# A change to a kernel

A Trainium2 kernel in raw Bass. Each change is traced through the code before it is run; then its result is given, and at the end why.

## The inputs

From the reference program:

~~~python
D_MODEL = 1024
BATCH = 1
SEQ = 1024
DEPTH = 1
DEC_BATCH = 8
DEC_SEQ = 4
PAST_LEN = 512
PAGE_SIZE = 128
SSM_WIDTH = D_MODEL // 2
SSM_GROUP = 16
N_SSM_GROUPS = SSM_WIDTH // SSM_GROUP
SSM_STATE = 64
N_HEADS = 8
HEAD_DIM = 64
ATTN_WIDTH = N_HEADS * HEAD_DIM
N_IDX_HEADS = 8
IDX_DIM = 64
TOPK_MAX = 256
Q_BLOCK = 128
N_BUCKETS = 32
MAX_DISTANCE = 128
D_FF = 4 * D_MODEL
EPS = 1e-6
IN_SPLITS = (SSM_WIDTH, ATTN_WIDTH, ATTN_WIDTH, ATTN_WIDTH, N_IDX_HEADS * IDX_DIM, IDX_DIM, N_IDX_HEADS, D_MODEL, D_MODEL)
D_IN = SSM_WIDTH + 3 * ATTN_WIDTH + N_IDX_HEADS * IDX_DIM + IDX_DIM + N_IDX_HEADS + 2 * D_MODEL
kernel_name = 'hybrid_s5_dsa_gated_decode_step'
~~~

The reference program's inputs, by name, type and shape:

~~~text
x_prompt: float32 [1, 1024, 1024]
x_sample: float32 [8, 4, 1024]
cache_k: float32 [1, 40, 128, 8, 64]
cache_v: float32 [1, 40, 128, 8, 64]
cache_kidx: float32 [1, 40, 128, 64]
state_ssm_re: float32 [1, 8, 32, 64]
state_ssm_im: float32 [1, 8, 32, 64]
page_table: int32 [8, 4]
rel_bias: float32 [32, 8]
norm1_g: float32 [1, 1024]
w_in: float32 [1, 1024, 4680]
q_norm_g: float32 [1, 64]
k_norm_g: float32 [1, 64]
ssm_a_re: float32 [1, 32, 64]
ssm_a_im: float32 [1, 32, 64]
ssm_log_dt: float32 [1, 32]
ssm_b_re: float32 [1, 32, 64, 16]
ssm_b_im: float32 [1, 32, 64, 16]
ssm_c_re: float32 [1, 32, 16, 64]
ssm_c_im: float32 [1, 32, 16, 64]
ssm_d: float32 [1, 512]
w_glu: float32 [1, 512, 512]
w_ssm_out: float32 [1, 512, 1024]
w_attn_out: float32 [1, 512, 1024]
w_o: float32 [1, 1024, 1024]
norm2_g: float32 [1, 1024]
w_up: float32 [1, 1024, 4096]
w_down: float32 [1, 4096, 1024]
~~~

## The kernel

This version passes the check below. Parts that the changes do not touch are left out, as marked.

~~~python
import math
from contextlib import ExitStack
import numpy as np
import concourse.bass as bass
from concourse import mybir
P = 128
D = 1024
KD = D // P
SEQ = 1024
NB, NS = 8, 4
T = SEQ + NB * NS
NT = SEQ // P + 1
H, HD = 8, 64
# ... lines 14 to 17 left out
NC = SEQ // L
# ... lines 19 to 26 left out
TOPK, TOPKS = 256, LS // 4
# ... lines 28 to 30 left out
NEG = 1e38
HIDE = 1e30
FIRST = TOPK // P
# ... lines 34 to 66 left out
def hybrid_kernel(nc, a, outs):
# ... lines 68 to 70 left out
    def sem(name):
        return nc.alloc_semaphore(name=name)
# ... lines 73 to 81 left out
    def view(off, *dims):
        n = int(np.prod(dims))
        assert off + n <= WORDS
        views[0] += 1
        skip = off % 8
        x = nc.alloc_sbuf_tensor_at(f"view{views[0]}_at{off}", [P, skip + n], F32,
                                    offset=ARENA_AT + 4 * (off - skip))
        return shaped(x[:, skip:skip + n], dims)
# ... lines 90 to 130 left out
    S = view(31896, 2, GP, SC)
# ... lines 132 to 192 left out
    at = 0
    for i in range(FIRST, NT - 1):
# ... lines 195 to 198 left out
    def keys_of(i):
        return P * (i + 1) if i < NT - 1 else LS
    all_scores = view(SC_AT, SC_WORDS)
    def scores(i):
        return all_scores[0:tw(i), sc_off[i]:sc_off[i] + keys_of(i)]
# ... lines 204 to 215 left out
    R = view(50600, 2, SEQ)
# ... lines 217 to 229 left out
    UNITS = [(i, h) for i in range(FIRST, NT - 1) for h in range(H)]
    PAIRS = len(UNITS) // 2 + 1
    SAMPLE = PAIRS - 2
    V_STEPS = [(n, k) for n in range(1, NT) for k in range(KD)]
    V_OF_PAIR = []
    for pair in range(PAIRS):
# ... lines 236 to 247 left out
    with nc.Block() as block:
# ... lines 249 to 303 left out
        def _(sp):
# ... lines 305 to 377 left out
            for n in range(NT):
                if n == NT - 1:
# ... lines 380 to 383 left out
                    sp.wait_ge(unit_mm, 2 * PAIRS)
# ... lines 385 to 429 left out
        def _(act):
            def square(i):
                act.wait_ge(x_in[i % NX], 16 * (i // NX + 1))
                n = tw(i)
                nc.scalar.activation(psum[0:n, 6:8, :], xt[i % NX][0:n, :].rearrange("p (a b) -> p a b", b=512),
                                     ACT.Square, accum_out=ss[0:n, i:i + 1]).then_inc(sq_done, 1)
# ... lines 436 to 537 left out
            for g in range(NG):
                for half in range(2):
                    nc.scalar.activation(
                        qiS[HD * g:HD * (g + 1)].rearrange("p b (m h) t -> p h m b t", h=2)[:, half, :, BG * g:BG * (g + 1)],
                        qiT[64 * half:64 * half + 64, :, SEQ + NS * BG * g:SEQ + NS * BG * (g + 1)]
# ... lines 543 to 562 left out
            for pair in range(PAIRS):
                for odd in range(2):
# ... lines 565 to 567 left out
                    if pair == SAMPLE:
                        nc.scalar.activation(Rb[odd], row[:, 0:LS], ACT.Relu, scale=HD ** -0.5).then_inc(relu_done, 1)
# ... lines 570 to 573 left out
                    nk_ = keys_of(UNITS[p][0])
                    nc.scalar.activation(R[:, p % 2, 0:nk_], row[:, 0:nk_], ACT.Relu, scale=HD ** -0.5).then_inc(relu_done, 1)
# ... lines 576 to 581 left out
        def _(dve):
# ... lines 583 to 593 left out
            def scale(i):
# ... lines 595 to 610 left out
            scale(0)
            mean(1)
            dve.wait_ge(g1_in, 16)
            for i in range(NT):
                if i + 1 < NT:
                    scale(i + 1)
# ... lines 617 to 763 left out
            for u, (i, h) in enumerate(UNITS):
# ... lines 765 to 767 left out
                nk_ = keys_of(i)
                sc_, r, w = scores(i), R[:, u % 2, 0:nk_], wsc[:, i, h:h + 1]
                if h == 0:
                    if i == 5:
                        dve.wait_ge(kern_st, 32)
                    v.tensor_scalar(sc_[:, 0:nk_ - P], r[:, 0:nk_ - P], w, None, ALU.mult)
                    v.scalar_tensor_tensor(sc_[:, nk_ - P:nk_], r[:, nk_ - P:nk_], w, tri, ALU.mult,
# ... lines 775 to 783 left out
        def _(pe):
# ... lines 785 to 897 left out
                pe.wait_ge(q, 4)
            pe.wait_ge(kern_ev, 8)
            def prompt_units(p):
                i, h = UNITS[p]
                nk_ = keys_of(i)
                u = ring_of(p)
                if u >= 2:
                    pe.wait_ge(relu_done, u - 1)
                for n0 in range(0, nk_, 512):
                    n1 = min(nk_, n0 + 512)
                    for odd in range(2):
                        half = slice(64 * odd, 64 * odd + 64)
                        last = mm(psum[:, 2 * ((u + odd) % 3) + n0 // 512, 0:n1 - n0], qiT[half, h // 2, i * P:(i + 1) * P],
                                  kiT[half, n0:n1], start=True, stop=True)
                        if n1 == nk_:
                            last.then_inc(unit_mm, 1)
            def pages_T(n):
                if n % BG == 0:
                    pe.wait_ge(pg_in[n // BG], 16 * BG * NPG)
                if n >= 1:
                    pe.wait_ge(pT_ev, n)
                for j in range(NPG):
                    last = tr(psum[0:HD, 7, j * P:(j + 1) * P], pg[:, n, j, :], ident)
                last.then_inc(pT_done, 1)
            def sample_units():
                pe.wait_ge(pT_ev, NB)
                pe.wait_ge(qiS_done, 4)
                pe.wait_ge(relu_done, 2 * SAMPLE - 1)
                for g in range(NG):
                    half = slice(HD * g, HD * (g + 1))
                    place = 2 * ((2 * SAMPLE + g) % 3)
                    for s_ in range(BG):
                        mm(psum[HR * s_:HR * (s_ + 1), place, :], qiS[half, BG * g + s_].rearrange("p h t -> p (h t)"),
                           kbT[s_][half, :], start=True, stop=True, tile_position=(HD * g, HR * s_))
                    for s_ in range(BG):
                        at_ = SEQ + NS * (BG * g + s_)
                        last = mm(psum[HR * s_:HR * (s_ + 1), place + 1, 0:NS],
                                  qiS[half, BG * g + s_].rearrange("p h t -> p (h t)"), kiT[half, at_:at_ + NS],
                                  start=True, stop=True, tile_position=(HD * g, HR * s_))
                    last.then_inc(unit_mm, 1)
            def sample_sums():
                pe.wait_ge(sel_done, NB)
                pe.wait_ge(relu_done, 2 * SAMPLE + 2)
                for g in range(NG):
                    for n0, n1 in ((0, PAST), (PAST, LS)):
                        last = mm(psum[0:NB * NS, SUMS + n0 // PAST, 0:n1 - n0], wsel[:, g, :], Rb[g][:, n0:n1],
                                  start=(g == 0), stop=(g == NG - 1))
                last.then_inc(sacc_done, 1)
            for pair in range(PAIRS):
                if pair == SAMPLE:
                    sample_units()
                else:
                    prompt_units(2 * pair if pair < SAMPLE else 2 * pair - 2)
                if pair == PAIRS - 1:
                    sample_sums()
                for n, k in V_OF_PAIR[pair]:
                    project_v(n, k)
                if pair in PAGE_OF_PAIR:
                    pages_T(PAGE_OF_PAIR[pair])
    nc.clear_and_free_semaphores([
        *x_in, par_loaded, g1_in, ident_done, zeroed, sq_done, mean_done, root_done, x_scaled,
        xT_done, sc_done, h_hi_done, h_lo_done, par_T, c_T, c_ev, dt_done, act_par, par_ready, u_mm, u_ev, u_st,
        tabs, kern_mm, kern_ev, kern_st, bt_T, *bt_ev, relb_done, bias_mm, bias_ev, *bias_st, dve_chain,
        pt_in, *pg_in, wi_st, v_mm, v_out, *v_st,
        wcol_in, ki_st, mm_done, ev_done, kw_T, kw_ev, wsc_done, qiS_done, unit_mm, relu_done, acc_done, pT_done, pT_ev,
        sacc_done, sel_done])
    nc.all_engine_barrier()
    st_in = view(45304 + WC, 2, P)
    Uy = view(36568, G, YC)
    M = view(40952, G, P)
    turn = view(36568, 2, GP, NC)
    turn_t = [view(o, GP * (NC // 2)) for o in (40664, 41688)]
    rot = [view(40664 + GP // 2 * NC * n, GP // 2, NC) for n in range(4)]
    vst = view(45304, 2, WC)
    wglu = view(27288, 4, AW)
    sgl = view(29336, 2, TH)
    nrm = view(30360, 3, WC)
    sqb = view(31128, 2, WC)
    gst = view(45048, 2, TH)
# ... lines 977 to 983 stand in the diff
    ysG = (view_r("ys_hi", 6424, 4, T), view_r("ys_lo", 2200, 4, T))
    masks = view(50600, 2 * (SC_WORDS // 4)).bitcast(BF16)
    WIDE = NT - 3
    wide_masks = view(50600 + sc_off[WIDE] // 2, (keys_of(WIDE) + keys_of(WIDE + 1)) // 2)
    NTK = NT - FIRST
    bits = [small(NTK) for _ in range(2)]
    keep_b, thr_b = (x.bitcast(I32) for x in bits)
    thr_f = bits[1]
    cnt = small(NTK)
    kvec = small(NTK)
    need = small(NTK)
    allow = small(NTK)
    allow2 = small(NTK)
    nudge = small(NTK)
    ONE_ULP = 2.0 ** -24 * (1 + 2.0 ** -12)
    ACT_TILES = (3, 6, 7)
    ALONE = 3
    H4 = WC // HD
    msq = small(2, H4)
    tb_in = sem("tb_in")
    def mask_of(i):
        return masks[0:tw(i), sc_off[i]:sc_off[i] + keys_of(i)]
    def counting(i):
        return all_scores[0:tw(i), 0:keys_of(i)] if i >= WIDE else wide_masks[0:tw(i), 0:keys_of(i)]
    def rounds_by_v(n):
        return ALONE + max(0, (n - 1) // 2)
    def rounds_by_gate(j):
        if j < 6:
            return ALONE + 4 + (2 * j) // 3
        if j < 27:
            return SCAN_AT + (j - 6) // 2
        return min(32, SCAN_AT + 10 + (4 * (j - 27)) // 5)
    def skew(h, rows_, cols):
        return bass.AP(tensor=bias_dram.tensor, offset=h * P * 3 * P + P - 1, ap=[[3 * P - 1, rows_], [1, cols]])
    GJ = [(c, m, t3) for c in range(8) for m in range(2) for t3 in range(3)]
    QJ = [(which, c, i) for which in range(2) for c in range(2) for i in range(NT)]
    LJ = [(m, t3) for m in range(4) for t3 in range(3)]
    VA = 3
    S0 = VA
    I0 = S0 + len(VSETS)
    V0 = [n if n < VA else I0 + 1 + n - VA for n in range(NT)]
    G0 = I0 + 1 + NT - VA
    Y0 = G0 + len(GJ)
    Q0 = Y0 + len(VSETS)
    L0 = Q0 + len(QJ)
    BANKS = 6
    SCAN_AT = 11
    def k_stores(n, slot):
        return len([m for m in range(2 * NT, n) if m % 3 == slot])
    with nc.Block() as block:
        mm_done = sem("s3_mm")
        out_done = sem("s3_out")
        m_zero = sem("s3_m_zero")
        m_in = sem("s3_m_in")
        uy_in = sem("s3_uy_in")
        st_loaded = sem("s3_st_loaded")
        pool_chain = sem("s3_pool_chain")
        turned = sem("s3_turned")
        scanned = sem("s3_scanned")
        v_st = [sem("s3_v_st0"), sem("s3_v_st1")]
        g_st = [sem("s3_g_st0"), sem("s3_g_st1")]
        ys_st = [sem("s3_ys_st0"), sem("s3_ys_st1")]
        yt_in = [sem(f"s3_yt_in{m}") for m in range(4)]
        gelu_done = sem("s3_gelu")
        state_T = sem("s3_state_T")
        so_done = sem("s3_so")
        so_st = sem("s3_so_st")
        masked = sem("s3_masked")
        thr_done = sem("s3_thr")
        act_counted = sem("s3_act_counted")
        dve_chain = sem("s3_dve_chain")
        sq_done = sem("s3_sq")
        mean_done = sem("s3_mean")
        root_done = sem("s3_root")
        bank_free = sem("s3_bank_free")
        nrm_done = sem("s3_nrm")
        T_done = sem("s3_T")
        T_ev = sem("s3_T_ev")
        k_st = [sem(f"s3_k_st{q}") for q in range(3)]
# ... lines 1063 to 1066 left out
        def _(sp):
# ... lines 1068 to 1104 left out
            for h in range(H):
                sp.dma_start(Tb[:, h, :], skew(h, P, 2 * P)).then_inc(tb_in, 16)
# ... lines 1107 to 1172 left out
        def _(act):
            counted = [ALONE]
            def count_until(r_end):
                while counted[0] < r_end:
                    act.wait_ge(thr_done, counted[0] + 1)
                    for i in ACT_TILES:
                        j = i - FIRST
                        nc.scalar.activation(mask_of(i), scores(i), ACT.Sign, bias=thr_f[:, j:j + 1], scale=-1.0,
                                             accum_out=cnt[:, j:j + 1]).then_inc(act_counted, 1)
# ... lines 1182 to 1231 left out
            def evac_T(n):
                which, c, i = QJ[n]
                act.wait_ge(T_done, n + 1)
                nc.scalar.activation((qT, kT)[which][:, 2 * c:2 * c + 2, i * P:i * P + tw(i)],
                                     psum[:, 6 + n % 2, 0:2 * P].rearrange("p (m t) -> p m t", t=P)[:, :, 0:tw(i)],
                                     ACT.Copy, scale=1.0 if which else HD ** -0.5).then_inc(T_ev, 1)
            for n, (which, c, i) in enumerate(QJ):
# ... lines 1239 to 1249 left out
                if n in (2 * NT, 2 * NT + 6):
                    for mm_ in range(n // (2 * NT + 6) * 2, n // (2 * NT + 6) * 2 + 2):
                        act.wait_ge(yt_in[mm_], 16)
                        nc.scalar.activation(y2[:, mm_, 0:SEQ].rearrange("p (c t) -> p t c", t=L), Yt[:, mm_, :, 0:NC],
                                             ACT.Gelu_apprx_tanh).then_inc(gelu_done, 1)
                        nc.scalar.activation(y2[:, mm_, SEQ:T].rearrange("p (b t) -> p t b", t=NS), Yt[:, mm_, 0:NS, NC + 1:YC],
# ... lines 1256 to 1358 left out
        def _(dve):
# ... lines 1360 to 1368 left out
            tiles = list(range(FIRST, NT))
# ... lines 1370 to 1372 left out
            for j, i in enumerate(tiles):
                k_ = TOPK if i < NT - 1 else TOPKS
                v.memset(allow[:, j:j + 1], float(keys_of(i) - k_))
                link(v.memset(allow2[:, j:j + 1], float(keys_of(i) - (2 * k_ if i in ACT_TILES else k_))))
            link(v.tensor_copy(allow_p, allow2))
            link(v.tensor_copy(r8_p, r8))
            def count(op, of):
                for j, i in enumerate(tiles):
                    if i in of:
                        ins = v.tensor_scalar(mask_of(i), scores(i), thr_f[0:tw(i), j:j + 1], None, op, ALU.add,
                                              accum_out=cnt[0:tw(i), j:j + 1])
# ... lines 1384 to 1431 left out
                if r < ALONE:
                    link(count(ALU.is_lt, tiles))
                    link(v.tensor_tensor(cnt if r == 0 else keep_b, cnt, allow, ALU.is_le))
                else:
                    link(count(ALU.is_lt, [i for i in tiles if i not in ACT_TILES]))
                    dve.wait_ge(act_counted, len(ACT_TILES) * (r - ALONE + 1))
                    link(v.tensor_tensor(keep_b, cnt, allow_p, ALU.is_le))
                if r == 0:
                    link(v.tensor_scalar(base_p, cnt, -1.0, None, ALU.add))
                else:
                    link(v.scalar_tensor_tensor(base_p, keep_b, bit, base_p, ALU.logical_shift_left, ALU.bitwise_xor))
            link(v.tensor_copy(thr_b, base_p))
            link(count(ALU.is_gt, tiles))
            past = slice(0, NTK - 1)
            link(v.tensor_tensor(nudge[:, past], cnt[:, past], kvec[:, past], ALU.is_ge))
            link(v.scalar_tensor_tensor(need[:, past], thr_f[:, past], -1.0, thr_f[:, past], ALU.mult, ALU.max))
            link(v.tensor_tensor(nudge[:, past], nudge[:, past], need[:, past], ALU.mult))
            link(v.scalar_tensor_tensor(thr_f[:, past], nudge[:, past], ONE_ULP, thr_f[:, past], ALU.mult, ALU.add))
            link(count(ALU.is_gt, ACT_TILES))
            link(v.tensor_tensor(need, kvec, cnt, ALU.subtract))
            for j, i in enumerate(tiles):
                s_, w, m_ = scores(i), tw(i), mask_of(i)
                c = counting(i)
                link(v.tensor_scalar(m_, s_, thr_f[0:w, j:j + 1], None, ALU.is_equal))
                link(v.tensor_tensor_scan(c, m_, m_, 0.0, ALU.add, ALU.max))
                link(v.scalar_tensor_tensor(m_, c, need[0:w, j:j + 1], m_, ALU.is_le, ALU.mult))
                link(v.scalar_tensor_tensor(m_, s_, thr_f[0:w, j:j + 1], m_, ALU.is_le, ALU.subtract))
                if i < NT - 1:
                    link(v.tensor_scalar(m_, m_, -HIDE, None, ALU.mult))
            v.memset(mark, 0.0).then_inc(masked, 1)
            def stat(n):
                r = own(QJ[n][2])
                ms = msq[r, n % 2, :]
                dve.wait_ge(sq_done, n + 1)
                if n >= 2:
                    dve.wait_ge(bank_free, n - 1)
                link(v.tensor_reduce(ms, sqb[r, n % 2, :].rearrange("p (h d) -> p h d", d=HD), AX.X, ALU.add))
                link(v.tensor_scalar(ms, ms, 1.0 / HD, EPS, ALU.mult, ALU.add))
                v.reciprocal(ms, ms).then_inc(mean_done, 1)
            def apply(n):
                which, c, i = QJ[n]
                r = own(i)
                w = tw(i)
                dve.wait_ge(root_done, n + 1)
                if n >= 3:
                    dve.wait_ge(T_done, n - 2)
                    if k_stores(n, n % 3):
                        dve.wait_ge(k_st[n % 3], 16 * k_stores(n, n % 3))
                out = nrm[r, n % 3, :].rearrange("p (h d) -> p h d", d=HD)
                v.tensor_tensor(out, psum[r, (Q0 + n) % BANKS, 0:WC].rearrange("p (h d) -> p h d", d=HD),
                                msq[r, n % 2, :].unsqueeze(2).broadcast_to([w, H4, HD]), ALU.mult).then_inc(bank_free, 1)
                dve.wait_ge(bank_free, n + 1)
                g = (qg, kg)[which]
                v.tensor_tensor(out, out, g[r, :].unsqueeze(1).broadcast_to([w, H4, HD]), ALU.mult).then_inc(nrm_done, 1)
            for n in range(len(QJ)):
                stat(n)
                if n:
                    apply(n - 1)
            apply(len(QJ) - 1)
            dve.wait_ge(gelu_done, 8)
            for j, (m, t3) in enumerate(LJ):
                dve.wait_ge(sig_done, j + 1)
                cols = slice(TH * t3, TH * (t3 + 1))
                v.tensor_tensor(ys_raw[:, m, cols], y2[:, m, cols], sgl[:, j % 2, :], ALU.mult).then_inc(glu_done, 1)
    spent = [tb_in, mm_done, out_done, m_zero, m_in, uy_in, st_loaded, pool_chain, turned, scanned, *v_st, *g_st, *ys_st,
             *yt_in, gelu_done, state_T, so_done, so_st, masked, thr_done, act_counted, dve_chain, sq_done, mean_done,
             root_done, bank_free, nrm_done, T_done, T_ev, *k_st, wglu_in, sig_done, glu_done]
    ya_raw = view(10648, 4, T)
    yaT = (view_r("ya_hi", 14872, 4, T), view_r("ya_lo", 10648, 4, T))
    vsb = view(27544, NT - 1, AW)
    vnew = [view(31640 + AW * b, AW) for b in range(5)]
    Pb = view(34712, 2, SEQ)
    PTs = [view(o + 512 * n, 4, P) for o in (32664, 21144) for n in range(4)]
    inv_b = [view(o, H, HD) for o in (25240, 25752)]
    inv_T = [view(o, 4, P) for o in (26264, 26776)]
    Kp = [view(19096, NPG, AW), view(6424, NPG, AW), view(8472, NPG, AW), qT[:, :, 0:AW], view(27544, NPG, AW),
          view(21144, NPG, AW), view(19096, NPG, AW), qT[:, :, 0:AW]]
    Vp = [view(23192, NPG, AW), view(14872, NPG, AW), view(16920, NPG, AW), view(25240, NPG, AW), view(29592, NPG, AW),
# ... lines 1510 to 1515 stand in the diff
    nmax2 = small(2, 2)
    k_in = [sem(f"k_in{q}") for q in range(NB)]
    v_in = [sem(f"v_in{q}") for q in range(NB)]
    PAIRS = [(i, m) for i in range(NT - 1) for m in range(4)]
    NPAIR = len(PAIRS)
    WIDE_ROWS = 4
    U_WIDE = 4 * WIDE_ROWS
    ON_ACT, ON_DVE = 0, 1
    groups = []
    p_groups = []
    inv_group = {}
    for u, (i, m) in enumerate(PAIRS):
        p_groups.append([])
        for hh in range(2):
            for b0 in range(0, i + 1, 4):
                eng = hh if i < WIDE_ROWS else (ON_ACT if b0 else ON_DVE)
                p_groups[u].append(len(groups))
                groups.append((u, hh, b0, min(4, i + 1 - b0), eng))
        if i and m == (1 if i < WIDE_ROWS else 0):
            inv_group[i - 1] = len(groups)
            groups.append((u, 0, -1, 4, ON_ACT))
    inv_group[NT - 2] = len(groups)
    groups.append((NPAIR, 0, -1, 4, ON_ACT))
    def turn_bank(g):
        return 4 + g % 2 if groups[g][0] < U_WIDE else 6
    def taken(g, eng):
        return len([n for n in range(g + 1) if groups[n][4] == eng])
    def slot(g):
        return len([n for n in range(g) if groups[n][2] >= 0])
    def in_slot(n):
        return [g for g in range(len(groups)) if groups[g][2] >= 0][n]
    def last_of(u, hh):
        return [g for g in p_groups[u] if groups[g][1] == hh][-1]
    def values_bank(i):
        return 6 + i % 2 if i < WIDE_ROWS else 7
    def page_of(sp, b, j):
        return sp.value_load(pt[0:1, b * NPG + j:b * NPG + j + 1], min_val=0, max_val=n_phys - 1)
    def load_page(sp, dst, name, page, done):
        sp.dma_start(dst, a[name].rearrange("l n r h d -> (l n) r (h d)")[bass.ds(page, 1)]
                     .rearrange("n r e -> (n r) e")).then_inc(done, 16)
    def load_new_v(sp, b):
        sp.dma_start(vnew[b % 5][0:NS, :], nv[1][NS * b:NS * (b + 1), :]).then_inc(v_in[b], 16)
    page_ids = {}
    def read_pages(sp, b):
        for j in range(NPG):
            page_ids[b, j] = page_of(sp, b, j)
    def load_keys(sp, b):
        for j in range(NPG):
            load_page(sp, Kp[b][:, j, :], "cache_k", page_ids[b, j], k_in[b])
    def load_values(sp, b):
        for j in range(NPG):
            load_page(sp, Vp[b][:, j, :], "cache_v", page_ids[b, j], v_in[b])
    def row_bank(u, hh):
        if u < U_WIDE:
            return 2 * (u % 2) + hh
        return 2 * ((2 * (u - U_WIDE) + hh) % 3)
    def row_of(u, hh):
        nk_ = keys_of(PAIRS[u][0])
        b0 = row_bank(u, hh)
        return psum[:, b0:b0 + (nk_ + 511) // 512, :].rearrange("p a b -> p (a b)")[:, 0:nk_]
    with nc.Block() as block:
        first_in = sem("s6_first_in")
        rest_in = sem("s6_rest_in")
        pool_done = sem("s6_pool")
        qk_done = sem("s6_qk")
        bias_done = sem("s6_bias")
        max_done = sem("s6_max")
        exp_done = sem("s6_exp")
        pT_done = sem("s6_pT")
        out_of = [sem("s6_out_act"), sem("s6_out_dve")]
        pv_done = sem("s6_pv")
# ... lines 1587 to 1592 stand in the diff
                sp.dma_start(vsb[:, 4 * part:4 * part + 4], nv[0].rearrange("(j p) e -> p j e", p=P)
                             [:, 4 * part:4 * part + 4]).then_inc(done, 16)
            for b in range(4):
                for h in range(H):
                    r0 = H * NS * b + NS * h
                    sp.dma_start(TbS[r0:r0 + NS, :], skew(h, NS, P + NS)).then_inc(rest_in, 16)
            for b in range(2):
                load_new_v(sp, b)
            for b in range(3):
                read_pages(sp, b)
                load_keys(sp, b)
                load_values(sp, b)
            for b in range(3, NB):
                read_pages(sp, b)
            sp.wait_ge(qk_done, 2 * U_WIDE)
            load_keys(sp, 3)
            sp.wait_ge(rest_in, 16 * (4 * H + 1))
        @block.gpsimd
        def _(pool):
            pool.memset(Qbd, 0.0).then_inc(pool_done, 1)
            pool.tensor_copy(eselb[0:NB * NS], hideb[0:NB * NS, 0:NB * NS].rearrange("p (b t) -> p b t", t=NS)
                             .unsqueeze(2).broadcast_to([NB * NS, NB, H, NS]))
            pool.wait_ge(pool_done, 1)
            for m in range(4):
                for half in range(2):
# ... lines 1618 to 1623 stand in the diff
            def rows_free(u):
                if u > U_WIDE:
                    pe.wait_ge(exp_done, 2 * u - 1)
                elif u == U_WIDE:
                    pe.wait_ge(exp_done, 2 * u)
                elif u >= 2:
                    pe.wait_ge(exp_done, 2 * u - 2)
                if u == U_WIDE + 1:
                    for eng in (ON_ACT, ON_DVE):
                        last_g = [g for g in p_groups[U_WIDE - 1] if groups[g][4] == eng][-1]
                        pe.wait_ge(out_of[eng], taken(last_g, eng))
            def products(u, n0, last_span):
                i, m = PAIRS[u]
                n1 = min(keys_of(i), n0 + 512)
                for hh in range(2):
                    rs = slice(64 * hh, 64 * hh + 64)
                    ins = mm(psum[:, row_bank(u, hh) + n0 // 512, 0:n1 - n0], qT[rs, m, i * P:(i + 1) * P], kT[rs, m, n0:n1],
                             start=True, stop=i >= FIRST)
                    if last_span and i >= FIRST:
                        ins.then_inc(qk_done, 1)
            def logits(u):
                i = PAIRS[u][0]
                rows_free(u)
                spans = list(range(0, keys_of(i), 512))[::-1]
                for n0 in spans:
                    products(u, n0, n0 == 0)
                if i < FIRST:
                    for hh in range(2):
                        mm(psum[:, row_bank(u, hh), i * P:(i + 1) * P], identb, trib, start=False,
                           stop=True).then_inc(qk_done, 1)
            def bank_free(g):
                before = g - 1 if turn_bank(g) == 6 else g - 2
                if before >= 0 and turn_bank(before) == turn_bank(g):
                    eng = groups[before][4]
                    pe.wait_ge(out_of[eng], taken(before, eng))
                elif turn_bank(g) == 6:
                    pe.wait_ge(y_done, WIDE_ROWS - 1)
            def turn_p(u, n):
                g = p_groups[u][n]
                _, hh, b0, cnt_, _ = groups[g]
                pe.wait_ge(exp_done, 2 * u + hh + 1)
                bank_free(g)
                for b in range(cnt_):
                    last = tr(psum[:, turn_bank(g), b * P:(b + 1) * P], Pb[:, hh, (b0 + b) * P:(b0 + b + 1) * P], ident)
                last.then_inc(pT_done, 1)
            def values(u, j0, j1):
                i, m = PAIRS[u]
                if j0 == 0:
                    if u == 0:
                        pe.wait_ge(first_in, 16)
                    if (i, m) == (4, 0):
                        pe.wait_ge(rest_in, 16 * (4 * H + 1))
                    if m == 0 and i >= 2:
                        pe.wait_ge(y_done, i - 1 if i < WIDE_ROWS else i)
                    for eng in (ON_ACT, ON_DVE):
                        last_g = [g for g in p_groups[u] if groups[g][4] == eng][-1]
                        pe.wait_ge(out_of[eng], taken(last_g, eng))
                for j in range(j0, j1):
                    for hh in range(2):
                        h = 2 * m + hh
                        g = [g for g in p_groups[u] if groups[g][1] == hh][j // 4]
                        last = mm(psum[64 * hh:64 * hh + 64, values_bank(i), m * P:(m + 1) * P],
                                  vsb[:, j, h * HD:(h + 1) * HD], PTs[slot(g) % 8][:, j % 4, :],
                                  start=(j == 0), stop=(j == i))
                if j1 == i + 1:
                    last.then_inc(pv_done, 1)
            def inverses(i):
                g = inv_group[i]
                bank_free(g)
                pe.wait_ge(inv_done, i + 1)
                x = inv_b[i % 2].rearrange("p h d -> p (h d)")
                for m in range(4):
                    last = tr(psum[:, turn_bank(g), m * P:(m + 1) * P], x[:, m * P:(m + 1) * P], ident)
                last.then_inc(pT_done, 1)
            def narrow(u):
                i, m = PAIRS[u]
                logits(u + 1)
                turn_p(u, 0)
                turn_p(u, 1)
                if m == 1 and i:
                    inverses(i - 1)
                if u:
                    values(u - 1, 0, PAIRS[u - 1][0] + 1)
            def wide(u):
                i, m = PAIRS[u]
                blocks = PAIRS[u - 1][0] + 1
                c1 = blocks // 2
                c2 = blocks - 1 if m == 0 else blocks
                if u + 1 < NPAIR:
                    rows_free(u + 1)
                    products(u + 1, 512, False)
                turn_p(u, 0)
                if u + 1 < NPAIR:
                    products(u + 1, 0, True)
                turn_p(u, 1)
                values(u - 1, 0, c1)
                turn_p(u, 2)
                values(u - 1, c1, c2)
                turn_p(u, 3)
                if m == 0:
                    values(u - 1, c2, blocks)
                    inverses(i - 1)
            logits(0)
            for u in range(U_WIDE):
                narrow(u)
            for u in range(U_WIDE, NPAIR):
                wide(u)
            inverses(NT - 2)
            values(NPAIR - 1, 0, NT - 1)
        @block.vector
        def _(dve):
            v = nc.vector
            def row_max(u, hh):
                i, m = PAIRS[u]
                nk_ = keys_of(i)
                near = min(nk_, 2 * P)
                n = 2 * u + hh
# ... lines 1741 to 1756 stand in the diff
                if slot(g) >= 8:
                    dve.wait_ge(pv_done, groups[in_slot(slot(g) - 8)][0] + 1)
                w = groups[g][3]
                v.tensor_copy(PTs[slot(g) % 8][:, 0:w, :],
                              psum[:, turn_bank(g), 0:w * P].rearrange("p (b t) -> p b t", t=P)).then_inc(out_of[ON_DVE], 1)
            def invert(i):
                dve.wait_ge(exp_done, H * (i + 1))
                v.reciprocal(rsum[:, i, :], rsum[:, i, :]).then_inc(recip_done, 1)
                dve.wait_ge(recip_done, i + 1)
                if i >= 2:
                    dve.wait_ge(pT_done, inv_group[i - 2] + 1)
                v.tensor_copy(inv_b[i % 2], rsum[:, i, :].unsqueeze(2).broadcast_to([P, H, HD])).then_inc(inv_done, 1)
            def finish(i):
                dve.wait_ge(pv_done, 4 * (i + 1))
                dve.wait_ge(out_of[ON_ACT], taken(inv_group[i], ON_ACT))
                v.tensor_tensor(ya_raw[:, :, i * P:(i + 1) * P], psum[:, values_bank(i), :].rearrange("p (m t) -> p m t", t=P),
                                inv_T[i % 2], ALU.mult).then_inc(y_done, 1)
            dve.wait_ge(tb_in, 16 * H)
            row_max(0, 0)
            row_max(0, 1)
            for u, (i, m) in enumerate(PAIRS[:U_WIDE]):
                row_max(u + 1, 0)
                row_max(u + 1, 1)
                if m == 0 and i:
                    invert(i - 1)
                evac(u, 1)
                if m == 2 and i:
                    finish(i - 1)
            invert(WIDE_ROWS - 1)
            for u in range(U_WIDE, NPAIR):
                i, m = PAIRS[u]
                evac(u, 0)
                if m == 1:
                    finish(i - 1)
                if u + 1 < NPAIR:
                    row_max(u + 1, 0)
                evac(u, 2)
                if u + 1 < NPAIR:
                    row_max(u + 1, 1)
                if m == 3:
                    invert(i)
            finish(NT - 2)
        @block.scalar
        def _(act):
            def evac(u, n):
                g = p_groups[u][n]
                act.wait_ge(pT_done, g + 1)
                if slot(g) >= 8:
                    act.wait_ge(pv_done, groups[in_slot(slot(g) - 8)][0] + 1)
                w = groups[g][3] * P
                nc.scalar.activation(PTs[slot(g) % 8].rearrange("p b t -> p (b t)")[:, 0:w], psum[:, turn_bank(g), 0:w],
                                     ACT.Copy).then_inc(out_of[ON_ACT], 1)
            def take_inverses(i):
                g = inv_group[i]
                act.wait_ge(pT_done, g + 1)
                if i >= 2:
                    act.wait_ge(y_done, i - 1)
                nc.scalar.activation(inv_T[i % 2].rearrange("p m t -> p (m t)"), psum[:, turn_bank(g), :],
                                     ACT.Copy).then_inc(out_of[ON_ACT], 1)
            def exps(u, hh):
                i, m = PAIRS[u]
                act.wait_ge(max_done, 2 * u + hh + 1)
                if u:
                    act.wait_ge(pT_done, last_of(u - 1, hh) + 1)
                nc.scalar.activation(Pb[:, hh, 0:keys_of(i)], row_of(u, hh), ACT.Exp, bias=nmax2[:, u % 2, hh:hh + 1],
                                     scale=1.0 if i < FIRST else -1.0,
                                     accum_out=rsum[:, i, 2 * m + hh:2 * m + hh + 1]).then_inc(exp_done, 1)
            exps(0, 0)
            exps(0, 1)
            for u, (i, m) in enumerate(PAIRS[:U_WIDE]):
                evac(u, 0)
                if m == 1 and i:
                    take_inverses(i - 1)
                exps(u + 1, 0)
                exps(u + 1, 1)
            for u in range(U_WIDE, NPAIR):
                i, m = PAIRS[u]
                if u > U_WIDE:
                    exps(u, 1)
                evac(u, 1)
                if u + 1 < NPAIR:
                    exps(u + 1, 0)
                evac(u, 3)
                if m == 0:
# ... lines 1841 to 1847 stand in the diff
    PTb = view(39048, NPG + 1, P)
    o_sb = view(36264, AW)
    Ps = view(49564, NG, LS)
    srs = small(NG)
    nmaxS = small(NG)
    wb = [view(o, 2, 4, P) for o in (51224, 38824)]
    wbh = [view_r(f"wb_hi{q}", o, 2, 4, P) for q, o in enumerate((37800, 40792))]
    wbl = [view_r(f"wb_lo{q}", o, 2, 4, P) for q, o in enumerate((36776, 41816))]
    wb_in = [sem("wb_in0"), sem("wb_in1")]
    wb_hi_done = sem("wb_hi")
    wb_lo_done = sem("wb_lo")
    def load_wb(eng, m):
        for r, name in enumerate(("w_ssm_out", "w_attn_out")):
            eng.dma_start(wb[m % 2][:, r], a[name].rearrange("l (k p) e -> p (l k) e", p=P)
                          [:, :, m * P:(m + 1) * P]).then_inc(wb_in[m % 2], 16)
    def own_rows(y, g, half):
        cols = slice(SEQ + NS * BG * g, SEQ + NS * BG * (g + 1))
        return y[64 * half:64 * half + 64, :, cols].rearrange("p m (b t) -> p m b t", t=NS)
    def diagonal(half):
        x = psum[64 * half:64 * half + 64, 4:6, :].rearrange("p a b -> p (a b)")
        x = x[:, NS * half:NS * half + 4 * (P + 2 * NS)].rearrange("p (m s) -> p m s", m=4)[:, :, 0:P]
        return x.rearrange("p m (b s) -> p m b s", s=HR)[:, :, :, 0:NS]
    with nc.Block() as block:
        smp_done = sem("s7_smp")
        kT_done = sem("s7_kT")
        kT_act = sem("s7_kT_act")
        kT_dve = sem("s7_kT_dve")
        qk_done = sem("s7_qk")
        bias_done = sem("s7_bias")
        max_done = sem("s7_max")
        exp_done = sem("s7_exp")
        recip_done = sem("s7_recip")
        pT_done = sem("s7_pT")
        pT_act = sem("s7_pT_act")
        pT_dve = sem("s7_pT_dve")
        pv_done = sem("s7_pv")
        o_done = sem("s7_o")
        oT_done = sem("s7_oT")
        hi_done = sem("s7_hi")
        lo_done = sem("s7_lo")
        high_done = sem("s7_high")
        low_done = sem("s7_low")
        @block.sync
        def _(sp):
            load_new_v(sp, 2)
            load_new_v(sp, 3)
            load_keys(sp, 4)
            load_values(sp, 3)
            load_keys(sp, 5)
            sp.wait_ge(kT_done, 4)
            load_keys(sp, 6)
            sp.wait_ge(kT_done, 16)
            load_keys(sp, 7)
            load_new_v(sp, 4)
            load_values(sp, 4)
            load_values(sp, 5)
            sp.wait_ge(kT_done, 4 * 5)
            load_values(sp, 7)
            sp.wait_ge(kT_done, 4 * 6)
            load_values(sp, 6)
            sp.wait_ge(pv_done, 1)
            for b in range(5, NB):
                load_new_v(sp, b)
            load_wb(sp, 0)
        @block.tensor
        def _(pe):
            mm, tr = nc.tensor.matmul, nc.tensor.transpose
            def keys_T(b):
                pe.wait_ge(k_in[b], 16 * NPG)
                for m in range(4):
                    n = 4 * b + m
                    if n >= 3:
                        pe.wait_ge((kT_act, kT_dve)[(n - 3) % 2], (n - 3) // 2 + 1)
                    for j in range(NPG):
                        last = tr(psum[:, TURNS[n % 3], j * P:(j + 1) * P], Kp[b][:, j, m * P:(m + 1) * P], ident)
                    last.then_inc(kT_done, 1)
            def logits(g):
                if g:
                    pe.wait_ge(exp_done, g)
                for n0, n1 in ((0, 512), (512, LS)):
                    mm(psum[:, 2 + n0 // 512, 0:n1 - n0], eselb[0:HR, BG * g:BG * (g + 1)].rearrange("p b h t -> p (b h t)"),
                       mask_of(NT - 1)[:, n0:n1], start=True, stop=False)
# ... lines 1930 to 1982 left out
        def _(dve):
# ... lines 1984 to 1993 left out
            def row_max(g):
                dve.wait_ge(qk_done, g + 1)
                x = psum[:, 2:4, :].rearrange("p a b -> p (a b)")
                v.tensor_tensor(x[:, PAST - P:LS], x[:, PAST - P:LS], TbS, ALU.add).then_inc(bias_done, 1)
                dve.wait_ge(bias_done, g + 1)
                v.tensor_reduce(nmaxS[:, g:g + 1], x[:, 0:LS], AX.X, ALU.max, negate=True).then_inc(max_done, 1)
# ... lines 2000 to 2019 left out
            v.tensor_copy(k_smp, kT[:, :, SEQ:T]).then_inc(smp_done, 1)
# ... lines 2021 to 2038 left out
        def _(act):
# ... lines 2040 to 2046 left out
            def exps(g):
                act.wait_ge(max_done, g + 1)
                nc.scalar.activation(Ps[:, g, :], psum[:, 2:4, :].rearrange("p a b -> p (a b)")[:, 0:LS], ACT.Exp,
                                     bias=nmaxS[:, g:g + 1], accum_out=srs[:, g:g + 1]).then_inc(exp_done, 1)
# ... lines 2051 to 2074 left out
            for m in range(4):
                nc.scalar.activation(yaT[0][:, m, 0:SEQ], ya_raw[:, m, 0:SEQ], ACT.Copy).then_inc(high_done, 1)
# ... lines 2077 to 2083 left out
        def _(pool):
# ... lines 2085 to 2089 left out
            for m in range(4):
                pool.wait_ge(high_done, 4 + m + 1)
                nc.gpsimd.tensor_tensor(yaT[1][:, m, 0:SEQ], ya_raw[:, m, 0:SEQ], f32(yaT[0][:, m, 0:SEQ]),
# ... lines 2093 to 2302 left out
    def piece(n):
# ... lines 2304 to 2307 left out
        return e, t0, w, max(0, min(w, SEQ - t0))
# ... lines 2309 to 2317 left out
    with nc.Block() as block:
# ... lines 2319 to 2371 left out
        y_done = sem("s9_y")
# ... lines 2373 to 2377 left out
        def _(sp):
# ... lines 2379 to 2506 left out
            for n in range(20):
# ... lines 2508 to 2511 left out
                else:
                    sp.wait_ge(y_done, n + 1 - sum(1 for m in Y_DVE if m < n))
                if wp:
                    sp.dma_start(y_prompt[0, t0:t0 + wp, cols], yout[0:wp, n % 8, :]).then_inc(y_st[n % 8], 16)
                if wp < w:
                    r0 = t0 + wp - SEQ
# ... lines 2518 to 2522 left out
        def _(pe):
# ... lines 2524 to 2651 left out
            for mt in range(4):
                if mt < 3:
                    pe.wait_ge(y_done, (2, 4, 5)[mt])
# ... lines 2655 to 2659 left out
            for mt in range(2):
                pe.wait_ge(y_done, (7, 9)[mt])
                down(n, mt)
            pe.wait_ge(drained, 4 * n)
            for i in range(5):
                if i in (0, 4):
                    pe.wait_ge(y_done, 10 if i == 0 else 11)
                turn_back(2, 4 + i % 4, i)
            for mt in range(2, 4):
                pe.wait_ge(y_done, 15)
# ... lines 2670 to 2674 left out
        def _(act):
# ... lines 2676 to 2786 left out
            def take_y(n):
# ... lines 2788 to 2793 left out
                nc.scalar.activation(yout[0:w, n % 8, :], psum[0:w, bank, :], ACT.Copy).then_inc(y_done, 1)
# ... lines 2795 to 2952 left out
        def _(dve):
# ... lines 2954 to 2970 left out
            def scale(q, part=range(KD)):
# ... lines 2972 to 3097 left out
            for n in range(len(OJ)):
# ... lines 3099 to 3101 left out
                if n == 23:
                    scale(0, range(0, 4))
                if n == 24:
                    scale(0, range(4, KD))
                    mean(1)
                if n == 25:
                    scale(1, range(0, 4))
                if n == 26:
                    scale(1, range(4, KD))
                if n == 28:
                    mean(2)
                if n == 29:
                    scale(2)
# ... lines 3115 to 3125 left out
            scale(3)
# ... lines 3127 to 3197 left out
OUTPUTS = [(1, SEQ, D), (NB, NS, D),
           (1, 1, SEQ, H, HD), (1, 1, SEQ, H, HD), (1, 1, SEQ, HD), (1, 1, G, SP_), (1, 1, G, SP_),
# ... lines 3200 to 3214 left out
~~~

## The check

Each version is built for the chip and then run in the instruction-level simulator with its race detector on. The run must end, and the outputs must be finite and agree with the reference within bounds. A version can fail by a data race, a semaphore race, a deadlock, NaN or inf, wrong values, a read of memory that it has not written, or a refusal by the build. The simulator fills memory that was never written with NaN and refuses most reads of bytes that still belong to an earlier tile. The race detector takes semaphore waits and drains, with what follows from them, as order. Queue order serves between TensorE's matmuls and transposes, except in the row-tile case below; on another engine it does not order a compute instruction's write after an earlier compute instruction's read, whatever the distance. It also counts as data races, when nothing orders them, two engines on one PSUM bank and 32-partition quadrant, reads included; two matmuls from different row tiles of one tiling mode into one bank and quadrant; and two Pool instructions in which different Q7 cores both read or both write the same 16 partitions, the cores being counted from each operand's start partition. A wait on an engine's compute instruction covers its earlier compute instructions. Most reads of SBUF or PSUM bytes last written under another tensor's name are refused, padding included.

## Change 1, to the kernel above

~~~diff
--- before.py
+++ after.py
@@ -977,7 +977,7 @@
     y2 = view(32344, 4, T)
     so = view(31640, 4 * P)
     Yt = view(45860, 4, L, YC)
-    Tb = view(36856, H, 2 * P)
+    Tb = view(36760, H, 2 * P)
     qT = view(39832, 4, T)
     kT = view(44056, 4, T)
     ys_raw = view(2200, 4, T)
@@ -1510,6 +1510,7 @@
           qT[:, :, AW:2 * AW], view(21144, NPG, AW), view(27544, NPG, AW)]
     Qbd = view(48280, NB, 4, H * NS)
     TbS = view(49304, P + NS)
+    head_mask = [view(o, SEQ) for o in (38808, 49564)]
     eselb = view(49436, P).bitcast(BF16).rearrange("p (b h t) -> p b h t", h=H, t=NS)
     rsum = small(NT - 1, H)
     nmax = small(2)
@@ -1587,6 +1588,8 @@
         recip_done = sem("s6_recip")
         inv_done = sem("s6_inv")
         y_done = sem("s6_y")
+        hmask_done = sem("s6_hmask")
+        far_done = sem("s6_far")
         @block.sync
         def _(sp):
             for part, done in ((0, first_in), (1, rest_in)):
@@ -1618,6 +1621,19 @@
                     rs, h = slice(64 * half, 64 * half + 64), 2 * m + half
                     pool.tensor_copy(Qbd[rs, :, m, NS * h:NS * (h + 1)],
                                      qT[rs, m, SEQ:T].rearrange("p (b t) -> p b t", t=NS)).then_inc(pool_done, 1)
+            pool.wait_ge(tb_in, 16 * H)
+            pool.wait_ge(pool_done, 9)
+            for u in range(4 * FIRST, NPAIR):
+                i, m = PAIRS[u]
+                far = keys_of(i) - 2 * P
+                for hh in range(2):
+                    if u > 4 * FIRST:
+                        pool.wait_ge(max_done, 2 * (u - 1) + hh + 1)
+                    if m == 0:
+                        pool.tensor_copy(head_mask[hh][:, 0:far], mask_of(i)[:, 0:far]).then_inc(far_done, 1)
+                        pool.wait_ge(far_done, 2 * (i - FIRST) + hh + 1)
+                    nc.gpsimd.tensor_tensor(head_mask[hh][:, far:far + 2 * P], mask_of(i)[:, far:far + 2 * P],
+                                            Tb[:, 2 * m + hh, :], ALU.add).then_inc(hmask_done, 1)
         @block.tensor
         def _(pe):
             mm, tr = nc.tensor.matmul, nc.tensor.transpose
@@ -1741,16 +1757,18 @@
                 nmax = nmax2[:, u % 2, hh:hh + 1]
                 dve.wait_ge(qk_done, n + 1)
                 x = row_of(u, hh)
-                v.tensor_tensor(x[:, nk_ - near:nk_], x[:, nk_ - near:nk_], Tb[:, 2 * m + hh, 2 * P - near:2 * P],
-                                ALU.add).then_inc(bias_done, 1)
-                dve.wait_ge(bias_done, n + 1)
+                if i < FIRST:
+                    v.tensor_tensor(x[:, nk_ - near:nk_], x[:, nk_ - near:nk_], Tb[:, 2 * m + hh, 2 * P - near:2 * P],
+                                    ALU.add).then_inc(bias_done, 1)
+                    dve.wait_ge(bias_done, n + 1)
                 if u >= 2:
                     dve.wait_ge(exp_done, n - 3)
                 if i < FIRST:
                     v.tensor_reduce(nmax, x, AX.X, ALU.max, negate=True).then_inc(max_done, 1)
                 else:
-                    v.tensor_tensor_reduce(out=x, in0=x, in1=mask_of(i), scale=-1.0, scalar=3e38, op0=ALU.add, op1=ALU.min,
-                                           accum_out=nmax).then_inc(max_done, 1)
+                    dve.wait_ge(hmask_done, n - 8 * FIRST + 1)
+                    v.tensor_tensor_reduce(out=x, in0=x, in1=head_mask[hh][:, 0:nk_], scale=-1.0, scalar=3e38, op0=ALU.add,
+                                           op1=ALU.min, accum_out=nmax).then_inc(max_done, 1)
             def evac(u, n):
                 g = p_groups[u][n]
                 dve.wait_ge(pT_done, g + 1)
@@ -1841,7 +1859,7 @@
                     take_inverses(i - 1)
             take_inverses(NT - 2)
     spent += [v8_st, *w_raw_in, w_hi_done, w_lo_done, uc_in, first_in, rest_in, pool_done, qk_done, bias_done, max_done, exp_done, pT_done, *out_of, pv_done, recip_done,
-              inv_done, y_done]
+              inv_done, y_done, hmask_done, far_done]
     KTs = [view(o, 4, LS) for o in (34200, 36856, 46120, 44056)]
     TURNS = (0, 1, 5)
     k_smp = view(38920, 4, NB * NS)
~~~

### Trace

1. The diff, hunk by hunk.
- Hunk 1: `Tb` moves from word 36856 to 36760, size 8 × 256 = 2048 words.
- Hunk 2: new `head_mask`, two views of 1024 words at 38808 and 49564.
- Hunk 3: new semaphores `hmask_done`, `far_done`.
- Hunk 4: a Pool loop over u = 8..31 copies the far part of `mask_of(i)` into `head_mask[hh]` and adds `Tb` to the near part. It touches `tb_in`, `pool_done`, `max_done`, `far_done`, `hmask_done`.
- Hunk 5: `row_max` keeps the bias add and the `bias_done` wait only for i < FIRST = 2. For i ≥ 2 it waits on `hmask_done` and reads `head_mask[hh]`.
- Hunk 6: both semaphores join `spent`.

2. Addresses in the attention block, in words.
- `Tb` was 36856..38904 and is now 36760..38808. 36760 % 8 = 0, so skip is 0.
- `Pb = view(34712, 2, SEQ)` ends at 34712 + 2048 = 36760, touching without overlap.
- `head_mask[0]` is 38808..39832, ending where `qT` begins (39832). The move of `Tb` frees 38808..38904 for it.
- `head_mask[1]` has 49564 % 8 = 4, so its tensor starts at 49560 and the view is 49564..50588, below `masks` at 50600.
- `eselb = view(49436, P)` covers 49436..49564, its tensor starting at 49432. Words 49560..49564 lie in the padding of `head_mask[1]`'s tensor and in the data of `eselb`. Pool writes `head_mask[1]` through `x[:, skip:skip + n]`, from 49564, so the `eselb` bytes keep their writer for the read in the next block.

3. Does the moved `Tb` land on live data in the block that loads it? The load `sp.dma_start(Tb[:, h, :], skew(h, P, 2 * P))` now also covers 36760..36856.
- `y2 = view(32344, 4, T)` with T = 1056 ends at 32344 + 4224 = 36568, below.
- `Uy`, `turn` and `turn_t`/`M`: `Uy` and `turn` both start at 36568. Head 0 of the old `Tb` began at 36856, 288 words into them. The new 96 words, 192..288 words in, belong to the same tensors, provided these are longer than 288 words: `Uy` is G × YC, `turn` 2 × GP × NC.
- The waits ahead of the load (lines 1068 to 1104) are left out. The first DMA, h = 0, covers both the new words and words 36856..37016, which the old h = 0 DMA covered behind the same waits. Printed lines show no view that begins or ends between 36568 and 36856 in that block.
- `wbl[0]` (36776), `o_sb` (36264), `KTs[1]` (36856), `wb[1]` (38824), `k_smp` (38920), `Ps` (49564) belong to later blocks. In the attention block SP loads only `vsb`, `TbS`, `vnew[0..1]`, `Kp[0..3]`, `Vp[0..2]`. These lie at 27544..33176 or thereabouts, 49304..49436, below 25240, or in `qT`; none enters either `head_mask` or `Tb`.

4. `pool_done` count. The `memset` gives 1, the eight `Qbd` copies give 8, total 9. `pool.wait_ge(pool_done, 9)` is reachable and is the final value. By the check's rule it covers the earlier `eselb` copy, which has no increment. `tb_in` reaches 16 × 8 = 128 in the previous block; DVE waits for the same value.

5. The Pool loop by hand, n = 2u + hh.
- u = 8 (i = 2, m = 0): keys = 384, far = 128. hh = 0 copies columns 0:128, `far_done` = 1, waits 2·0 + 0 + 1 = 1, adds 128:384, `hmask_done` = 1. hh = 1: `far_done` = 2, wait 2, `hmask_done` = 2.
- u = 9 (m = 1): waits `max_done` ≥ 17, then 18; rewrites 128:384 only.
- u = 12 (i = 3): far = 256; copy 0:256, `far_done` waits 3 and 4; add 256:512.
- u = 31 (i = 7, m = 3): far = 768, columns 768:1024, within the 1024 words; `max_done` waits 61 and 62.
- Final `far_done` is 12 at u = 28: 2·5 + 1 + 1 = 12. far is never zero.

6. Read after write on `head_mask`. DVE waits `hmask_done` ≥ n − 16 + 1. For (8,0) that is 1, for (8,1) 2, for (31,1) 48, the 48th and last add. The count of add (u,hh) is 2(u − 8) + hh + 1 = n − 15, which agrees. The far copy precedes that add with a `far_done` wait between, so it is covered too. Every column 0:nk_ read was written under the `head_mask` name for this i.

7. Write after read on `head_mask`. DVE runs `row_max` in order (0,0), (0,1), (1,0), ..., each adding 1 to `max_done`, so `row_max(u−1, hh)` makes it 2(u − 1) + hh + 1. Pool waits for exactly that before both the copy and the add at (u,hh). The first writes, at u = 8, follow only uses of those bytes in earlier blocks.

8. Pool against Pool. The Trainium skill, "GPSIMD Engine Reference", warns that consecutive Pool instructions are no barrier between cores. All new operands start at partition 0 over 128 partitions, so each core keeps its own 16. The `Qbd` copies that start at partition 64 are finished at `pool_done` ≥ 9. Add (u,hh) overwrites add (u−1,hh), ordered through `hmask_done`, the DVE reduce, then `max_done`.

9. Deadlock? Add (u,hh) needs `row_max(u−1,hh)`; `row_max(u,hh)` needs add (u,hh). The chain steps back one u each time and ends at u = 8, which waits only on `tb_in`, `pool_done` and its own copy. Pool's in-order queue holds (u,1) behind (u,0), needing `row_max(u−1,1)`, which DVE issues before `row_max(u,0)`. No cycle forms.

10. The removed bias add and its wait. `bias_done` now rises for n = 0..15 only, with waits n + 1 ≤ 16. For i ≥ 2 `dve.wait_ge(qk_done, n + 1)` remains and orders the reduce after the matmuls; `exp_done` ≥ n − 3 still guards `nmax2`. ACT's `exps` waits on `max_done`, PE's `rows_free` on `exp_done`; neither used `bias_done`. The next block makes its own `s7_bias`.

11. Operands and values. The Pool add reads bf16 `mask_of(i)` and fp32 `Tb` and writes fp32, all in SBUF with matching shapes [128, 256]; no PSUM operand reaches Pool. Whether Pool takes mixed input dtypes the Trainium skill does not say outright; it says the ordinary elementwise path computes in fp32. The reduce has one PSUM input and one SBUF input. For i ≥ 2, near = 256, so the old slice of `Tb` was the whole row on columns nk_ − 256:nk_, equal to far:far + 256. The mask holds 0 or −1e30; mask + bias gives the bias or about −1e30, finite, the same sum regrouped.

12. Forecast. No fault follows from the printed lines. The riskiest new access is Pool's rewrite of `head_mask[hh]` after DVE's read, closed by `pool.wait_ge(max_done, 2 * (u - 1) + hh + 1)`. Residual doubt lies in the 96 words that `Tb` gains and in the mixed-dtype Pool add. The version should pass.

Verdict before the run: it passes the check (chance of passing: 80 in 100).

### Result

The version passed the check. It also gave the right result on a Trainium2 chip.

## Why change 1 passed

A near version failed with a data race:

~~~text
RaceCondition: Serialization hazard (Pool instruction with Q7 core 0 reading SBUF partitions 64-79 then Pool instruction with Q7 core 4 reading SBUF partitions 64-79): the earlier instruction is Pool instruction #115 and engine Pool is only synchronized with Pool instructions through #106 when the current instruction issues; two Q7 cores both reading, or both writing, the same 16 SBUF partitions at the same time can corrupt data and hang the Pool engine (seen on trn2 hardware). Make the Pool engine wait for the earlier instruction's completion before it issues the current one.
Earlier instruction:
[cut]
~~~

From that version to this one:

~~~diff
--- before.py
+++ after.py
@@ -1590,4 +1590,5 @@
         y_done = sem("s6_y")
         hmask_done = sem("s6_hmask")
+        far_done = sem("s6_far")
         @block.sync
         def _(sp):
@@ -1622,4 +1623,5 @@
                                      qT[rs, m, SEQ:T].rearrange("p (b t) -> p b t", t=NS)).then_inc(pool_done, 1)
             pool.wait_ge(tb_in, 16 * H)
+            pool.wait_ge(pool_done, 9)
             for u in range(4 * FIRST, NPAIR):
                 i, m = PAIRS[u]
@@ -1629,5 +1631,6 @@
                         pool.wait_ge(max_done, 2 * (u - 1) + hh + 1)
                     if m == 0:
-                        pool.tensor_copy(head_mask[hh][:, 0:far], mask_of(i)[:, 0:far])
+                        pool.tensor_copy(head_mask[hh][:, 0:far], mask_of(i)[:, 0:far]).then_inc(far_done, 1)
+                        pool.wait_ge(far_done, 2 * (i - FIRST) + hh + 1)
                     nc.gpsimd.tensor_tensor(head_mask[hh][:, far:far + 2 * P], mask_of(i)[:, far:far + 2 * P],
                                             Tb[:, 2 * m + hh, :], ALU.add).then_inc(hmask_done, 1)
@@ -1857,5 +1860,5 @@
             take_inverses(NT - 2)
     spent += [v8_st, *w_raw_in, w_hi_done, w_lo_done, uc_in, first_in, rest_in, pool_done, qk_done, bias_done, max_done, exp_done, pT_done, *out_of, pv_done, recip_done,
-              inv_done, y_done, hmask_done]
+              inv_done, y_done, hmask_done, far_done]
     KTs = [view(o, 4, LS) for o in (34200, 36856, 46120, 44056)]
     TURNS = (0, 1, 5)
~~~

The change puts new Pool instructions behind the `Qbd` copies, half of which start at partition 64 (`rs = slice(64 * half, 64 * half + 64)`). The check counts cores from each operand's start partition. A copy with half = 1 has core 0 on partitions 64-79. A new 128-partition instruction has core 4 there. The rule comes from the message and the check: two cores must not both read, or both write, the same 16 partitions unordered. It goes by partition, so different tensors do not help. The Trainium skill, "GPSIMD Engine Reference", says consecutive Pool instructions are no barrier between cores. On trn2 this has been seen to corrupt data and hang the engine, as the message says; the near version was not run on a chip.

`pool.wait_ge(pool_done, 9)` closes it: one `memset` plus 4 × 2 copies, so all eight have completed. The near version had only `pool.wait_ge(tb_in, 16 * H)` there, which orders nothing on Pool. The pair is likely a half = 1 `Qbd` copy reading `qT` (#115) and the first new instruction, the far copy at u = 8.

`far_done` separates the far copy from the add; a version without it alone is not run. In the earlier kernel this block's Pool lines end at the `Qbd` copies, so no such instruction followed them in this block.

The trace in hindsight. Step 8 decided it: it named the `Qbd` copies that start at partition 64 and closed them with `pool_done` ≥ 9, counted in step 4 as 1 + 8. Step 3 rested on left-out lines for the waits ahead of the `Tb` load, and on the unprinted sizes of `Uy` and `turn`. The result settles both doubts of step 12. The 96 added words of `Tb` (36856 − 36760) raised no race in the check. The Pool add of bf16 and fp32 built and gave right values, on the chip run too.

To carry over. When new Pool instructions are appended after Pool instructions whose operands start at another partition (0 against 64), and different Q7 cores would both read, or both write, the same 16 partitions, check for a wait that covers the earlier ones or an explicit drain, even where the tensors differ and both only read.
